# A change to a kernel

A Trainium2 kernel in Tile. Each change is traced through the code before it is run; then its result is given, and at the end why.

## The inputs

From the reference program:

~~~python
D_MODEL = 1024
BATCH = 1
SEQ = 256
DEPTH = 2
CTX_LEN = 256
GRID_W = 64
HEAD_DIM = 64
N_MOD = 9
D_FF = 2816
EPS = 1e-6
NEG_INF = -1e30
NA_HEADS = 4
NA_WIN_H_MAX = 8
NA_WIN_W = 16
NA_QCB = 16
NA_KCB = 32
NA_WIDTH = NA_HEADS * HEAD_DIM
POOL_WINDOWS = (2, 4, 8, 16)
POOL_GROUPS = 4
POOL_WIDTH = 256
POOL_GC = POOL_WIDTH // POOL_GROUPS
GQA_Q_HEADS = 8
GQA_KV_HEADS = 2
GQA_GROUP = GQA_Q_HEADS // GQA_KV_HEADS
GQA_QB = 128
GQA_Q_WIDTH = GQA_Q_HEADS * HEAD_DIM
GQA_KV_WIDTH = GQA_KV_HEADS * HEAD_DIM
ROPE_THETA = 10000.0
OFF_A_Q = 0
OFF_A_K = OFF_A_Q + NA_WIDTH
OFF_A_V = OFF_A_K + NA_WIDTH
OFF_B_U = OFF_A_V + NA_WIDTH
OFF_C_Q = OFF_B_U + POOL_WIDTH
OFF_C_K = OFF_C_Q + GQA_Q_WIDTH
OFF_C_V = OFF_C_K + GQA_KV_WIDTH
D_IN = OFF_C_V + GQA_KV_WIDTH
D_MIX = NA_WIDTH + POOL_WIDTH + GQA_Q_WIDTH
kernel_name = 'hybrid_na_pool_gqa_macaron_dit'
_drawn_inputs = setup_inputs
def setup_inputs(seed: int = 0) -> dict:
    key = jax.random.key(seed)
    ks = jax.random.split(key, 20)
    nrm = jax.random.normal
    f32 = jnp.float32
    return {
        'x': nrm(ks[0], (BATCH, SEQ, D_MODEL), f32),
        'c': nrm(ks[1], (BATCH, D_MODEL), f32),
        'ctx': nrm(ks[2], (BATCH, CTX_LEN, D_MODEL), f32),
        'c_ctx': nrm(ks[3], (D_MODEL,), f32),
        'w_ada': nrm(ks[4], (DEPTH, D_MODEL, N_MOD * D_MODEL), f32) * D_MODEL ** -0.5,
        'b_ada': nrm(ks[5], (DEPTH, N_MOD * D_MODEL), f32) * 0.02,
        'norm_g': 1.0 + 0.05 * nrm(ks[6], (DEPTH, 3, D_MODEL), f32),
        'ffn1_up': nrm(ks[7], (DEPTH, D_MODEL, 2 * D_FF), f32) * D_MODEL ** -0.5,
        'ffn1_down': nrm(ks[8], (DEPTH, D_FF, D_MODEL), f32) * D_FF ** -0.5,
        'ffn2_up': nrm(ks[9], (DEPTH, D_MODEL, 2 * D_FF), f32) * D_MODEL ** -0.5,
        'ffn2_down': nrm(ks[10], (DEPTH, D_FF, D_MODEL), f32) * D_FF ** -0.5,
        'w_in': nrm(ks[11], (DEPTH, D_MODEL, D_IN), f32) * D_MODEL ** -0.5,
        'w_out': nrm(ks[12], (DEPTH, D_MIX, D_MODEL), f32) * D_MIX ** -0.5,
        'na_rpb': nrm(ks[13], (DEPTH, NA_HEADS, 2 * NA_WIN_H_MAX - 1, 2 * NA_WIN_W - 1), f32) * 0.1,
        'pool_w': nrm(ks[14], (DEPTH, POOL_GROUPS, POOL_GC, POOL_GC), f32) * POOL_GC ** -0.5,
        'pool_scale': 1.0 + 0.1 * nrm(ks[15], (DEPTH, POOL_WIDTH), f32),
        'q_norm_g': 1.0 + 0.05 * nrm(ks[16], (DEPTH, HEAD_DIM), f32),
        'k_norm_g': 1.0 + 0.05 * nrm(ks[17], (DEPTH, HEAD_DIM), f32),
        'final_g': 1.0 + 0.05 * nrm(ks[18], (D_MODEL,), f32),
    }
def setup_inputs(seed=0):
    import zlib
    import numpy as np
    out = dict(_drawn_inputs(seed))
    spreads = {}
    factors = {'na_rpb': 8.0, 'q_norm_g': 8.0, 'k_norm_g': 8.0}
    for name, (base, spread) in spreads.items():
        noise = np.random.default_rng([zlib.crc32(name.encode()), seed]).standard_normal(out[name].shape)
        drawn = base * np.exp(spread * noise) if base else spread * noise
        out[name] = __import__('jax').numpy.asarray(drawn.astype(out[name].dtype))
    for name, factor in factors.items():
        out[name] = (out[name] * factor).astype(out[name].dtype)
    return out
~~~

## The kernel

This version passes the check below. Parts that the changes do not touch are left out, as marked.

~~~python
from contextlib import ExitStack
import numpy as np
import concourse.bass as bass
import concourse.tile as tile
from concourse import mybir
from concourse._compat import with_exitstack
F32 = mybir.dt.float32
F32R = mybir.dt.float32r
I32 = mybir.dt.int32
AF = mybir.ActivationFunctionType
ALU = mybir.AluOpType
AX = mybir.AxisListType
D = 1024
KD = 8
TX = 256
NT = 512
DFF = 2816
NEG = -1.0e30
EPS = 1e-6
RSQRT_MAGIC = 1597463007.0 - 4194304.0
FPARTS = [(0, 8), (8, 6), (14, 8)]
RAW_BUFS = 3
T2K = 10
W_BUFS = 7
# ... lines 25 to 33 left out
):
    nc = tc.nc
    PSUM = bass.MemoryType.PSUM
    const = ctx.enter_context(tc.tile_pool(name="const", bufs=1))
    rawp = ctx.enter_context(tc.tile_pool(name="rawp", bufs=RAW_BUFS))
    wp = ctx.enter_context(tc.tile_pool(name="wp", bufs=W_BUFS))
    actp = ctx.enter_context(tc.tile_pool(name="actp", bufs=2))
    tmp = ctx.enter_context(tc.tile_pool(name="tmp", bufs=3))
    small = ctx.enter_context(tc.tile_pool(name="small", bufs=3))
    dramp = ctx.enter_context(tc.tile_pool(name="dramp", bufs=1, space=bass.MemoryType.DRAM))
    ps_mm = ctx.enter_context(tc.tile_pool(name="ps_mm", bufs=5, space=PSUM))
    ps_aux = ctx.enter_context(tc.tile_pool(name="ps_aux", bufs=2, space=PSUM))
    ps_ada = ctx.enter_context(tc.tile_pool(name="ps_ada", bufs=1, space=PSUM))
    PE, ACT, DVE, POOL, SP = nc.tensor, nc.scalar, nc.vector, nc.gpsimd, nc.sync
    hT = const.tile([128, KD, NT], F32, name="hT")
    ident = const.tile([128, 128], F32, name="ident")
    rot = const.tile([128, 128], F32, name="rot")
    rope = const.tile([128, 2, TX], F32, name="rope")
    mask = const.tile([128, 64], mybir.dt.uint32, name="mask")
    ones = const.tile([128, 1], F32, name="ones")
    hind = const.tile([128, 2], F32, name="hind")
    colsA = const.tile([128, 112], F32, name="colsA")
    colsB = const.tile([128, 112], F32, name="colsB")
    sc = const.tile([128, KD, 32], F32, name="sc")
    modT = const.tile([128, 144, 2], F32, name="modT")
    gsc = const.tile([128, 6, KD, 2], F32, name="gsc")
    hgt = const.tile([128, 4, KD, 2], F32, name="hgt")
    bm = const.tile([128, 2048], F32, name="bm")
    edge = const.tile([128, 2, 4, 8], F32, name="edge")
    pwbd = const.tile([128, 2, 128], F32, name="pwbd")
    def mm_bank(dt=F32):
        return ps_mm.tile([128, 512], dt, tag="mm", name="mm")
    def aux_bank():
        return ps_aux.tile([128, 512], F32, tag="aux", name="aux")
    pending = []
    clock = [0.0]
    def later(us, fn):
        pending.append([clock[0] + us, fn])
    def tick(us):
        clock[0] += us
        while True:
            ready = [p for p in pending if p[0] <= clock[0]]
            if not ready:
                return
            p = min(ready, key=lambda q: q[0])
            pending.remove(p)
            p[1]()
    def flush():
        while pending:
            p = min(pending, key=lambda q: q[0])
            pending.remove(p)
            p[1]()
# ... lines 86 to 88 left out
    def add_main(src3, shape, splits):
        stream.append(("main", src3, shape, splits))
    def add_ada(g, k):
        stream.append(("ada", g, k))
    def emit_load():
        item = stream[st["load"]]
        raw = rawp.tile([128, 2048], F32, tag="raw", name="raw")
# ... lines 96 to 116 left out
    raw_wants = []
    def loads():
        while raw_wants and st["raws"] < RAW_BUFS:
            st["raws"] += 1
            raw_wants.pop(0)()
        while st["load"] < len(stream) and st["raws"] < RAW_BUFS:
            emit_load()
    ada_ps = {}
    def ada_quantum(g, k, raw):
        if k == 0:
            ada_ps[g] = ps_ada.tile([128, 512], F32, tag="ada", name="ada")
        ps = ada_ps[g]
        for j in range(4):
            PE.matmul(out=ps[32 * j:32 * j + 32, :], lhsT=sc[:, k, :], rhs=raw[:, j * 512:(j + 1) * 512],
                      start=(k == 0), stop=(k == KD - 1))
        st["raws"] -= 1
        loads()
        if k == KD - 1:
            ada_finish(g)
    def ada_finish(g):
        ps = ada_ps.pop(g)
        sb = tmp.tile([128, 512], F32, tag="t2k", bufs=T2K, name="adasb")
        ACT.copy(out=sb, in_=ps)
        def fin():
# ... lines 141 to 144 left out
            for half in range(2):
                m = 2 * g + half
                l, mod = divmod(m, 9)
                bsrc = colsA[:, mod * 8:mod * 8 + 8] if l == 0 else colsB[:, mod * 8:mod * 8 + 8]
                for s in range(2):
                    DVE.tensor_tensor(
# ... lines 151 to 155 left out
                derived(l, mod)
        later(1.0, fin) if g else fin()
    def derived(l, mod):
        sl = modT[:, l * 72 + mod * 8:l * 72 + mod * 8 + 8, :]
        i = mod // 3
        if mod % 3 == 1:
            o = 72 + i * 8
            DVE.scalar_tensor_tensor(
                out=gsc[:, l * 3 + i], in0=sl, scalar=1.0,
                in1=(colsB if l else colsA)[:, o:o + 8, None].to_broadcast([128, 8, 2]), op0=ALU.add, op1=ALU.mult)
        elif mod in (2, 8):
            DVE.tensor_scalar(out=hgt[:, l * 2 + (mod == 8)], in0=sl, scalar1=0.5, scalar2=None, op0=ALU.mult)
    def next_main(force=False):
        while (force or not st.get("hold")) and st["split"] < len(stream) and stream[st["split"]][0] == "ada" and ("raw", st["split"]) in slots:
            _, g, k = stream[st["split"]]
            raw = slots.pop(("raw", st["split"]))
            later(0.0, lambda g=g, k=k, raw=raw: ada_quantum(g, k, raw))
            st["split"] += 1
        return ("raw", st["split"]) in slots and stream[st["split"]][0] == "main"
    def run_ada():
        i = st["split"]
        if i < len(stream) and stream[i][0] == "ada" and st.get("sub", 0) == 0 and ("raw", i) in slots:
            _, g, k = stream[i]
            st["split"] += 1
            ada_quantum(g, k, slots.pop(("raw", i)))
            tick(0.93)
            return True
        return False
    def emit_split():
        if not next_main(True):
            tick(0.0)
            assert next_main(True)
        i, j = st["split"], st.get("sub", 0)
        _, src, shape, splits = stream[i]
        raw = slots[("raw", i)]
        a, b = shape
        v = raw[:, 0:a * b].rearrange("p (a b) -> p a b", a=a)
        sl = splits[j](v)
        n0, n1 = sl.shape[1], sl.shape[2]
        w = wp.tile([128, 2, 1024], F32R, tag="w", name="w")
        wh = w[:, 0, 0:n0 * n1].rearrange("p (a b) -> p a b", a=n0)
        wl = w[:, 1, 0:n0 * n1].rearrange("p (a b) -> p a b", a=n0)
        ACT.copy(out=wh, in_=sl)
        DVE.tensor_tensor(out=wl, in0=sl, in1=wh.bitcast(F32), op=ALU.subtract)
        slots[("w", st["nslot"])] = (wh, wl)
        st["nslot"] += 1
        st["out"] += 1
        j += 1
        if j == len(splits):
            slots.pop(("raw", i))
            st["raws"] -= 1
            i, j = i + 1, 0
            loads()
        st["split"], st["sub"] = i, j
    st["nslot"] = 0
    st["take"] = 0
    st["look"] = W_BUFS - 1
    def pump():
        while st["out"] < st["look"] and next_main():
            emit_split()
    def take():
        while st["nslot"] <= st["take"]:
            emit_split()
        s = slots.pop(("w", st["take"]))
        st["take"] += 1
        return s
    def done(n=1):
        st["out"] -= n
        pump()
    MM = {512: 0.2138, 256: 0.1079}
    def mm3(ps, pairs, n, start, stop):
        last = len(pairs) - 1
        for i, ((wh, wl), (ah, al)) in enumerate(pairs):
            PE.matmul(out=ps, lhsT=wh, rhs=ah, start=start and i == 0, stop=False)
            PE.matmul(out=ps, lhsT=wh, rhs=al, start=False, stop=False)
            PE.matmul(out=ps, lhsT=wl, rhs=ah, start=False, stop=stop and i == last)
            tick(3 * MM[n])
    def wcol(slot, k, j):
        return slot[0][:, k, j * 128:(j + 1) * 128], slot[1][:, k, j * 128:(j + 1) * 128]
    def acol(a, k, lo, hi):
        return a[:, 0, k, lo:hi], a[:, 1, k, lo:hi]
    accs = {}
    adds = []
    def acc_chunk(vs, k):
        lo, hi = vs[0] * TX, vs[-1] * TX + TX
        if k == 0:
            if 0 in vs:
                accs["sum"] = tmp.tile([128, NT], F32, tag="acc", bufs=1, name="acc")
            for v in vs:
                accs[v] = [accs["sum"][:, v * TX:v * TX + TX]]
            ACT.activation(out=accs["sum"][:, lo:hi], in_=hT[:, k, lo:hi], func=AF.Square)
            return
        sq = tmp.tile([128, NT], F32, tag="t2k", bufs=T2K, name="sq")[:, 0:hi - lo]
        ACT.activation(out=sq, in_=hT[:, k, lo:hi], func=AF.Square)
        if k == KD - 1:
            for v in vs:
                accs[v].append(sq[:, v * TX - lo:v * TX - lo + TX])
        else:
            acc = accs["sum"]
            adds.append(lambda: DVE.tensor_tensor(out=acc[:, lo:hi], in0=acc[:, lo:hi], in1=sq, op=ALU.add))
            later(0.9, lambda: adds and adds.pop(0)())
    def rsqrt(ps, n, scale):
        vv = small.tile([128, 40], F32, tag="rs_v", name="rs_v")[:, 0:n]
        y = small.tile([128, 40], F32, tag="rs_y", name="rs_y")[:, 0:n]
        t = small.tile([128, 40], F32, tag="rs_t", name="rs_t")[:, 0:n]
        DVE.tensor_scalar(out=vv, in0=ps, scalar1=0.5 * scale, scalar2=0.5 * EPS, op0=ALU.mult, op1=ALU.add)
        DVE.tensor_scalar(out=y.bitcast(I32), in0=vv.bitcast(I32), scalar1=-0.5, scalar2=RSQRT_MAGIC, op0=ALU.mult, op1=ALU.add)
        for _ in range(3):
# ... lines 264 to 266 left out
            else:
                DVE.tensor_tensor(out=t, in0=y, in1=y, op=ALU.mult)
                DVE.tensor_tensor(out=t, in0=t, in1=vv, op=ALU.mult)
            DVE.scalar_tensor_tensor(out=y, in0=t, scalar=1.5, in1=y, op0=ALU.subtract, op1=ALU.mult, reverse0=True)
        return y
    rstds = {}
    def stat(v):
        while adds:
            adds.pop(0)()
        ps = aux_bank()
        terms = accs[v]
        for tb in range(2):
            for i, s in enumerate(terms):
                PE.matmul(out=ps[:, tb:tb + 1], lhsT=s[:, tb * 128:(tb + 1) * 128], rhs=ones, start=(i == 0), stop=(i == len(terms) - 1))
        rstds[v] = rsqrt(ps[:, 0:2], 2, 1.0 / D)
    def spread(v):
        rb = aux_bank()
        for tb in range(2):
            PE.matmul(out=rb[:, tb * 128:(tb + 1) * 128], lhsT=rstds[v][:, tb:tb + 1].to_broadcast([128, 128]), rhs=ident, start=True, stop=True)
        return rb
    def apply(v, i, a, pace=0.0, rb=None):
        rb = rb or spread(v)
        cols = slice(v * TX, v * TX + TX)
        l, n = divmod(i, 3)
        ts = {}
        def low(k):
            ah, al = acol(a, k, v * TX, v * TX + TX)
            sh = modT[:, l * 72 + 3 * n * 8 + k, v:v + 1]
            DVE.scalar_tensor_tensor(out=al, in0=ts.pop(k), scalar=sh, in1=ah.bitcast(F32), op0=ALU.add, op1=ALU.subtract)
        def step(k):
            if k < KD:
                t = ts[k] = tmp.tile([128, TX], F32, tag="nt", bufs=3, name="nt")
                DVE.scalar_tensor_tensor(out=t, in0=hT[:, k, cols], scalar=gsc[:, i, k, v:v + 1], in1=rb[:, 0:TX], op0=ALU.mult, op1=ALU.mult)
                ACT.activation(out=acol(a, k, v * TX, v * TX + TX)[0], in_=t, func=AF.Identity, bias=modT[:, l * 72 + 3 * n * 8 + k, v:v + 1])
            if k:
                low(k - 1)
        nxt = [0]
        def upto(k):
            while nxt[0] <= min(k, KD):
                nxt[0] += 1
                step(nxt[0] - 1)
        for k in range(KD + 1):
            if pace and k:
                later(pace * k, lambda k=k: upto(k))
            else:
                upto(k)
        return upto
    def act_tile(dt=F32R):
        t = actp.tile([128, 8192], dt, tag="act", name="act")
        return t.rearrange("p (s k t) -> p s k t", s=2, k=KD)
    def resid(ps, k, v, gate):
        cols = slice(v * TX, v * TX + TX)
        DVE.scalar_tensor_tensor(out=hT[:, k, cols], in0=ps, scalar=gate[:, k, v:v + 1], in1=hT[:, k, cols], op0=ALU.mult, op1=ALU.add)
    def halves(both):
        return (0, 1) if both else (0,)
    def proj_out(src, kl, ppair, gate, both, final, after):
        n = NT if both else TX
        nsl = KD // ppair
        for i in range(nsl - 2 if final else nsl):
            s = take()
            pss = [mm_bank() for _ in range(ppair)]
            for k in range(kl):
                for j in range(ppair):
                    mm3(pss[j][:, 0:n], [(wcol(s, k, j), src(k, 0, n))], n, k == 0, k == kl - 1)
            for j in range(ppair):
                for v in halves(both):
                    resid(pss[j][:, v * TX:v * TX + TX], ppair * i + j, v, gate)
                if final:
                    acc_chunk(halves(both), ppair * i + j)
            done()
        if not final:
            return
        sl = [take() for _ in range(2)]
        for v in halves(both):
            for i in range(2):
                for j in range(ppair):
                    ch = ppair * (nsl - 2 + i) + j
                    ps = mm_bank()
                    mm3(ps[:, 0:TX], [(wcol(sl[i], k, j), src(k, v * TX, v * TX + TX)) for k in range(kl)], TX, True, True)
                    resid(ps[:, 0:TX], ch, v, gate)
                    acc_chunk((v,), ch)
            after(v)
        st["out"] -= 2
        later(6.0, pump)
    def boundary(i):
        a = {}
        did = {}
        def go(v):
            if ("go", v) not in did:
                st_(v)
                did["go", v] = True
                if "t" not in a:
                    a["t"] = act_tile()
                did[v] = apply(v, i, a["t"], 0.8)
        def st_(v):
            if ("st", v) not in did:
                did["st", v] = True
                stat(v)
        def after(v):
            later(1.4, lambda: st_(v))
            later(3.5, lambda: go(v))
        def need(v, k):
            go(v)
            did[v](k + 1)
        a["need"] = need
        return a, after
    def by_halves(sl, a, both, evac, slot_order=False):
        for v in halves(both):
            pss = [mm_bank(), mm_bank()]
            order = [(k, j, b) for k in range(KD) for j in range(2) for b in range(2)]
            if slot_order:
                order.sort(key=lambda o: (o[1], o[0]))
            for k, j, b in order:
                a["need"](v, k)
                mm3(pss[b][:, j * TX:(j + 1) * TX], [(wcol(sl[b][j], k, 0), acol(a["t"], k, v * TX, v * TX + TX))], TX, k == 0 and j == 0, k == KD - 1 and j == 1)
            evac(v, pss)
        done(4)
    def up_evac(pa, pb, g, m, nm, lo, hi):
        shp = "p (m t) -> p m t"
        n = nm * (hi - lo)
        s = tmp.tile([128, 512], F32, tag="t2k", bufs=T2K, name="sil")
        u = tmp.tile([128, 512], F32, tag="t2k", bufs=T2K, name="gf")
        ACT.activation(out=s[:, 0:n], in_=pa[:, 0:n], func=AF.Silu)
        def rest():
            DVE.tensor_tensor(out=u[:, 0:n], in0=s[:, 0:n], in1=pb[:, 0:n], op=ALU.mult)
            uv = u[:, 0:n].rearrange(shp, m=nm)
            gh, gl = g[:, 0, m:m + nm, lo:hi], g[:, 1, m:m + nm, lo:hi]
            ACT.copy(out=gh, in_=uv)
            DVE.tensor_tensor(out=gl, in0=uv, in1=gh.bitcast(F32), op=ALU.subtract)
        return rest
    def ffn(a, gate, both, after, split_first, prep=None):
        n = NT if both else TX
        for pi, (f0, nf) in enumerate(FPARTS):
            if pi == 1 and prep:
                prep()
            g = act_tile()
            m = 0
            if pi == 0 and split_first:
                sl = [take() for _ in range(4)]
                by_halves((sl[0::2], sl[1::2]), a, both, lambda v, pss: up_evac(pss[0], pss[1], g, 0, 2, v * TX, v * TX + TX)(), a.get("first", False))
                m = 2
            while m < nf:
                pa, pb = mm_bank(), mm_bank()
                s = take()
                mm3(pa[:, 0:n], [(wcol(s, k, 0), acol(a["t"], k, 0, n)) for k in range(KD)], n, True, True)
                rest = up_evac(pa, pb, g, m, 1, 0, n)
                done()
                s = take()
                mm3(pb[:, 0:n], [(wcol(s, k, 0), acol(a["t"], k, 0, n)) for k in range(KD)], n, True, True)
                rest()
                done()
                m += 1
            proj_out(lambda k, lo, hi, g=g: acol(g, k, lo, hi), nf, 1, gate, both, pi == 2, after)
    def ffn_stream(up, down, ada=(), first=False):
        ada = list(ada)
        c0 = lambda v: v[:, :, 0:128]
        c1 = lambda v: v[:, :, 128:256]
        def fill():
            if ada:
                add_ada(*ada.pop(0))
        for f0, nf in FPARTS:
            for m in range(0, nf, 2):
                f = (f0 + m) * 128
                for j in range(2):
                    fj = f + j * 128
                    srcs = [up[:, o + fj:o + fj + 128].rearrange("(k p) f -> p k f", p=128) for o in (0, DFF)]
                    add_main(srcs, (KD, 256), [c0, c1])
                    if first and m + j == 0:
                        continue
                    fill()
                    if first and m + j == 5:
                        fill()
            first = False
            for dp in range(4):
                add_main(down[f0 * 128:(f0 + nf) * 128, dp * 256:(dp + 1) * 256].rearrange("(k p) d -> p k d", p=128), (nf, 256), [c0, c1])
        while ada:
            fill()
    def attn_stream(l, ada=()):
        ada = list(ada)
        w = w_in[l]
        c0 = lambda v: v[:, :, 0:128]
        c1 = lambda v: v[:, :, 128:256]
        k0 = lambda v: v[:, 0:4, :]
        k1 = lambda v: v[:, 4:8, :]
        def blk(lo):
            return w[:, lo:lo + 256].rearrange("(k p) f -> p k f", p=128)
        def fill():
            if ada:
                add_ada(*ada.pop(0))
        add_main(blk(256), (KD, 256), [c0, c1])
        add_main(blk(1536), (KD, 256), [c0, c1])
        add_main(blk(0), (KD, 256), [c0, c1])
        add_main(blk(512), (KD, 256), [k0, k1])
        add_main(blk(768), (KD, 256), [k0, k1])
        for j in range(2):
            srcs = [w[:, 1024 + t * 256 + j * 128:1024 + t * 256 + j * 128 + 128].rearrange("(k p) f -> p k f", p=128) for t in range(2)]
            cc = [lambda v, i=i: v.rearrange("p k (t c) -> p (k t) c", t=2)[:, :, i * 64:(i + 1) * 64] for i in range(2)]
            add_main(srcs, (KD, 256), cc)
        for part in range(2):
            for dq in range(2):
                for _ in range((0, 4, len(ada), 0)[2 * part + dq]):
                    fill()
                src = w_out[l][part * 512:(part + 1) * 512, dq * 512:(dq + 1) * 512].rearrange("(k p) d -> p k d", p=128)
                add_main(src, (4, 512), [lambda v: v[:, :, 0:256], lambda v: v[:, :, 256:512]])
    def attn_prep(l):
        if l == 0:
            ACT.dma_start(out=mask, in_=k_mask)
            ACT.dma_start(out=rot, in_=k_rot)
            ACT.dma_start(out=edge, in_=k_edge)
            ACT.dma_start(out=rope, in_=k_rope.rearrange("s p t -> p s t"))
        POOL.memset(bm, NEG)
        POOL.memset(pwbd, 0.0)
        for g in range(4):
            p0 = 64 * (g % 2)
            POOL.dma_start(out=pwbd[p0:p0 + 64, g // 2, p0:p0 + 64], in_=pool_w[l, g])
        tab = dramp.tile([4, 64, 465], F32, tag="tab", name="tab")
        POOL.dma_start(out=tab, in_=bass.AP(tensor=na_rpb.tensor, offset=l * 4 * 465, ap=[[465, 4], [0, 64], [1, 465]]))
        def go():
            braw = rawp.tile([128, 2048], F32, tag="raw", name="braw")
# ... lines 486 to 490 left out
            def ready():
                DVE.copy_predicated(
                    out=bm.rearrange("p (t k) -> p t k", k=64),
                    mask=mask[:, None, :].to_broadcast([128, 32, 64]),
                    data=braw.rearrange("p (t k) -> p t k", k=64))
                st["raws"] -= 1
                loads()
            later(15.0, ready)
        raw_wants.append(go)
    qng = lambda l: colsB[:, 108 + l:109 + l]
    kng = lambda l: colsB[:, 110 + l:111 + l]
    def attention(l, a, both):
# ... lines 503 to 505 left out
        B = actp.tile([128, 8192], F32, tag="act", name="qkv")
        o0 = [0]
        def carve(n, pat, **kw):
            r = B[:, o0[0]:o0[0] + n].rearrange(pat, **kw)
            o0[0] += n
            return r
# ... lines 512 to 519 left out
        A = a["t"]
        bmv = bm.rearrange("p (t h k) -> p t h k", t=2, h=4)
        O = [None]
        sl = [take() for _ in range(4)]
        def rotate(q, n):
            rp = aux_bank()
            rv = rp[:, 0:n * TX].rearrange("p (c t) -> p c t", c=n)
            for i in range(n):
                PE.matmul(out=rv[:, i, :], lhsT=rot, rhs=q[:, i, :], start=True, stop=True)
            t = tmp.tile([128, 512], F32, tag="t2k", bufs=T2K, name="rot_t")
            tv = t[:, 0:n * TX].rearrange("p (c t) -> p c t", c=n)
            DVE.tensor_tensor(out=tv, in0=rv, in1=rope[:, 1:2, :].to_broadcast([128, n, TX]), op=ALU.mult)
            POOL.tensor_tensor(out=q, in0=q, in1=rope[:, 0:1, :].to_broadcast([128, n, TX]), op=ALU.mult)
            def add():
                DVE.tensor_tensor(out=q, in0=q, in1=tv, op=ALU.add)
            later(1.5, add)
        ksq = tmp.tile([128, 512], F32, tag="t2k", bufs=T2K, name="ksq")
        def k_post():
            pst = aux_bank()
            for tb in range(4):
                PE.matmul(out=pst[:, tb * 2:tb * 2 + 2], lhsT=ksq[:, tb * 128:(tb + 1) * 128], rhs=hind, start=True, stop=True)
            rk = rsqrt(pst[:, 0:8], 8, 1.0 / 64)
            rotate(kc[:, 0:TX].rearrange("p (c t) -> p c t", c=1), 1)
            def fin():
                rb = aux_bank()
                for tb in range(4):
                    for g in range(2):
                        PE.matmul(out=rb[64 * g:64 * g + 64, tb * 128:(tb + 1) * 128], lhsT=rk[:, 2 * tb + g:2 * tb + g + 1].to_broadcast([128, 64]), rhs=ident, start=True, stop=True)
                DVE.tensor_tensor(out=kc, in0=kc, in1=rb, op=ALU.mult)
                vt = aux_bank()
                for tb in range(4):
                    PE.transpose(vt[:, tb * 128:(tb + 1) * 128], vcT[:, tb * 128:(tb + 1) * 128], ident)
                ACT.copy(out=vc.rearrange("p b f -> p (b f)"), in_=vt)
            later(4.0, fin)
        def evac_k(v, pss):
            lo, hi = v * TX, v * TX + TX
            ACT.copy(out=ka[:, :, lo:hi], in_=pss[0].rearrange("p (c t) -> p c t", c=2))
            ACT.activation(out=kc[:, lo:hi], in_=pss[1][:, 0:TX], func=AF.Copy, scale=kng(l))
            ACT.activation(out=ksq[:, lo:hi], in_=pss[1][:, 0:TX], func=AF.Square)
            ACT.copy(out=vcT[:, lo:hi], in_=pss[1][:, TX:NT])
        by_halves((sl[0:2], sl[2:4]), a, True, evac_k)
        later(2.5, k_post)
        for j in range(2):
            s = take()
            ps = mm_bank()
            mm3(ps[:, 0:nx], [(wcol(s, k, 0), acol(A, k, 0, nx)) for k in range(KD)], nx, True, True)
            ACT.activation(out=qa[:, j, 0:nx], in_=ps[:, 0:nx], func=AF.Copy, scale=0.125)
            done()
        def token_major(dst, n):
            s0, s1 = take(), take()
            for tb in range(n):
                ps = mm_bank()
                for k in range(KD):
                    s = s0 if k < 4 else s1
                    mm3(ps[:, 0:TX], [(acol(A, k, tb * 128, tb * 128 + 128), (s[0][:, k % 4, :], s[1][:, k % 4, :]))], TX, k == 0, k == KD - 1)
                    if k % 4 == 3:
                        yield
                (ACT.copy if tb % 2 else DVE.tensor_copy)(out=dst[:, tb, :], in_=ps[:, 0:TX])
            done(2)
        for _ in token_major(va, 4):
            pass
        pmd = [tmp.tile([128, 512], F32, tag="t2k", bufs=T2K, name="pmd") for _ in range(2)]
        for b in range(2):
            ACT.dma_start(out=pmd[b].rearrange("p (g t) -> p g t", g=4), in_=k_pool[b])
        rq8 = small.tile([128, 40], F32, tag="rq8", bufs=1, name="rq8")
        PT = {}
        def rows(kind, h):
            if kind == "na":
                return 64 * (h % 2), qa[:, h // 2], ka[:, h // 2]
            return 64 * (h // 4), qc[:, h % 4], kc
        def scores(br, kind, hs, t):
            S = [mm_bank() for _ in hs]
            for tt in ((t,) if br == "x" else (0, 1)):
                for i, h in enumerate(hs):
                    p0, q, k = rows(kind, h)
                    q0 = tt * 128 + (0 if br == "x" else TX)
                    PE.matmul(out=S[i] if br == "x" else S[i][:, tt * TX:(tt + 1) * TX], lhsT=q[p0:p0 + 64, q0:q0 + 128],
                              rhs=k[p0:p0 + 64, (0 if br == "x" else TX):NT], start=True, stop=True)
            tick(1.7)
            return [soft(br, kind, h, t, S[i]) for i, h in enumerate(hs)]
        def soft(br, kind, h, t, S):
            n = 1 if br == "x" else 2
            w = 512 // n
            nm = small.tile([128, 8], F32, tag="nm", bufs=6, name="nm")
            P = tmp.tile([128, 512], F32, tag="t2k", bufs=T2K, name="P")
            if br == "x" and kind == "na":
                DVE.tensor_tensor(out=S[:, 0:TX], in0=S[:, 0:TX], in1=bmv[:, t, h, :], op=ALU.add)
            DVE.tensor_reduce(out=nm[:, 0:n], in_=S.rearrange("p (n k) -> p n k", n=n), axis=AX.X, op=ALU.max, negate=True)
            rq = None
            if kind == "gqa":
                rq = rq8[:, t * 8 + h:t * 8 + h + 1] if br == "x" else rq8[:, 16 + h:16 + h + 9:8]
                DVE.tensor_tensor(out=nm[:, 0:n], in0=nm[:, 0:n], in1=rq, op=ALU.mult)
            for i in range(n):
                kw = dict(scale=rq[:, i:i + 1]) if rq is not None else {}
                ACT.activation(out=P[:, i * w:(i + 1) * w], in_=S[:, i * w:(i + 1) * w], func=AF.Exp, bias=nm[:, i:i + 1], accum_out=nm[:, 2 + i:3 + i], **kw)
            def norm():
                DVE.reciprocal(out=nm[:, 4:4 + n], in_=nm[:, 2:2 + n])
                for i in range(n):
                    DVE.tensor_scalar(out=P[:, i * w:(i + 1) * w], in0=P[:, i * w:(i + 1) * w], scalar1=nm[:, 4 + i:5 + i], scalar2=None, op0=ALU.mult)
            return P, norm
        def flip(br, kind, hs, t, Ps):
            nkb = 4 if br == "x" else 2
            for h, (P, _) in zip(hs, Ps):
                key = (br, kind, h // 2)
                if key not in PT:
                    PT[key] = [wp.tile([128, 2, nkb, TX], F32, tag="w", name="PT"), 0]
                pt = PT[key][0]
                tp = aux_bank()
                if br == "x":
                    for kb in range(4):
                        PE.transpose(tp[:, kb * 128:(kb + 1) * 128], P[:, kb * 128:(kb + 1) * 128], ident)
                    dst, src = pt[:, h % 2, :, t * 128:(t + 1) * 128], tp.rearrange("p (b t) -> p b t", b=4)
                else:
                    for kb in range(2):
                        for tt in range(2):
                            PE.transpose(tp[:, kb * TX + tt * 128:kb * TX + (tt + 1) * 128], P[:, tt * TX + kb * 128:tt * TX + (kb + 1) * 128], ident)
                    dst, src = pt[:, h % 2].rearrange("p b t -> p (b t)"), tp
                tick(0.45)
                ACT.copy(out=dst, in_=src)
                PT[key][1] += 1
                if PT[key][1] == nkb:
                    if O[0] is None:
                        ready.append(key)
                    else:
                        later(0.9, lambda key=key: pv(*key))
        ready = []
        def pv(br, kind, hp):
# ... lines 647 to 650 left out
            for kb in range(nkb):
                for i in range(2):
                    h = 2 * hp + i
                    vv, f0 = (va, h * 64) if kind == "na" else (vc, (h // 4) * 64)
                    PE.matmul(out=ps[64 * i:64 * i + 64, 0:TX], lhsT=vv[:, kb + 2 * v, f0:f0 + 64], rhs=pt[:, i, kb, :], start=(kb == 0), stop=(kb == nkb - 1))
            tick(0.43 * nkb)
            ch = hp if kind == "na" else 4 + hp
            oh, ol = acol(O[0], ch, v * TX, v * TX + TX)
            ACT.copy(out=oh, in_=ps[:, 0:TX])
            DVE.tensor_tensor(out=ol, in0=ps[:, 0:TX], in1=oh.bitcast(F32), op=ALU.subtract)
        def run(jobs, fill):
            prev = None
            for job in jobs + [None]:
                cur = (job, scores(*job)) if job else None
                fill()
                if prev:
                    for _, norm in prev[1]:
                        norm()
                    fill()
                    flip(*prev[0], prev[1])
                prev = cur
        qst = []
        def rest_in():
            yield from token_major(u, nb)
            qst.append(ps_ada.tile([128, 512], F32, tag="ada", name="qst") if False else mm_bank())
            for j in range(2):
                sl = [take(), take()]
                for i in range(2):
# ... lines 679 to 681 left out
                    for k in range(KD):
                        mm3(ps[:, 0:nx], [((wq[0][:, k], wq[1][:, k]), acol(A, k, 0, nx))], nx, k == 0, k == KD - 1)
                        if k % 2 == 1 and k < KD - 1:
                            yield
                    done()
                    ACT.activation(out=qc[:, cchunk, 0:nx], in_=ps[:, 0:nx], func=AF.Copy, scale=qng(l))
                    sq = tmp.tile([128, 512], F32, tag="t2k", bufs=T2K, name="qsq")
                    ACT.activation(out=sq[:, 0:nx], in_=ps[:, 0:nx], func=AF.Square)
                    def qstat(sq=sq, cchunk=cchunk):
                        for tb in range(nb):
                            o = tb * 8 + cchunk
                            PE.matmul(out=qst[0][:, o:o + 5:4], lhsT=sq[:, tb * 128:(tb + 1) * 128], rhs=hind, start=True, stop=True)
                    later(3.0, qstat)
                    yield
                later(3.0, lambda j=j: rotate(qc[:, 2 * j:2 * j + 2, 0:TX], 2))
        gate = modT[:, l * 72 + 40:l * 72 + 48, :]
        def rest_out():
            for i in range(4):
                s = take()
                for j in range(2):
                    ps = mm_bank()
                    for k in range(4):
                        mm3(ps[:, 0:nx], [(wcol(s, k, j), acol(O[0], k, 0, nx))], nx, k == 0, k == 3)
                        if k % 2 == 1:
                            yield
                    for v in halves(both):
                        resid(ps[:, v * TX:v * TX + TX], 2 * i + j, v, gate)
                done()
        def pooled(v):
            ps = mm_bank()
            pv_ = ps.rearrange("p (c t) -> p c t", c=2)
            for g in range(4):
# ... lines 714 to 716 left out
                for tb in range(2):
                    PE.matmul(out=o[:, tb * 128:(tb + 1) * 128], lhsT=ug[tb], rhs=pmd[tb][:, g * 128:(g + 1) * 128], start=(g < 2 and tb == 0), stop=False)
                PE.matmul(out=o[:, 128:136], lhsT=ug[0], rhs=edge[:, 0, g, :], start=False, stop=False)
                PE.matmul(out=o[:, 120:128], lhsT=ug[1], rhs=edge[:, 1, g, :], start=False, stop=(g >= 2))
            tick(1.7)
            y = tmp.tile([128, 512], F32, tag="t2k", bufs=T2K, name="y")
            ACT.copy(out=y, in_=ps)
            def fin():
                ps2 = mm_bank()
                for ch in range(2):
                    PE.matmul(out=ps2[:, ch * TX:(ch + 1) * TX], lhsT=pwbd[:, ch, :], rhs=y[:, ch * TX:(ch + 1) * TX], start=True, stop=True)
                for ch in range(2):
                    s = colsB[:, 104 + 2 * l + ch:105 + 2 * l + ch]
                    oh, ol = acol(O[0], 2 + ch, v * TX, v * TX + TX)
                    ACT.activation(out=oh, in_=ps2[:, ch * TX:(ch + 1) * TX], func=AF.Copy, scale=s)
                    DVE.scalar_tensor_tensor(out=ol, in0=ps2[:, ch * TX:(ch + 1) * TX], scalar=s, in1=oh.bitcast(F32), op0=ALU.mult, op1=ALU.subtract)
            later(1.5, fin)
        def steps(gen, us):
            t0 = clock[0]
            while clock[0] < t0 + us:
                if next(gen, "end") == "end":
                    return
        st["look"] = W_BUFS - 3
        st["hold"] = True
        gen = rest_in()
        run([("x", "na", (2 * hp, 2 * hp + 1), t) for hp in range(2) for t in range(2)], lambda: steps(gen, 2.6))
        for _ in gen:
            pass
        st["look"] = 2
        O[0] = act_tile()
        def rq_ready():
            rq = rsqrt(qst[0][:, 0:nb * 8], nb * 8, 1.0 / 64)
            DVE.tensor_scalar(out=rq8[:, 0:nb * 8], in0=rq, scalar1=0.125, scalar2=None, op0=ALU.mult)
        later(3.5, rq_ready)
        for key in ready:
            pv(*key)
        pooled(0)
        if both:
            run([("c", "na", (2 * hp, 2 * hp + 1), 0) for hp in range(2)], lambda: None)
            pooled(1)
        tick(2.0)
        gen = rest_out()
        started = [0]
        def fill():
            started[0] += 1
            if started[0] % 2 and started[0] > 2 or not run_ada():
                steps(gen, 1.2)
            pump()
        jobs = [("x", "gqa", (c4, c4 + 4), t) for c4 in range(4) for t in range(2)]
        if both:
            jobs += [("c", "gqa", (c4, c4 + 4), 0) for c4 in range(4)]
        run(jobs, fill)
        for _ in gen:
            pass
        flush()
        st["hold"] = False
        st["look"] = W_BUFS - 1
        pump()
        return O[0]
    def w_out_phase(l, O, both, after):
        gate = modT[:, l * 72 + 40:l * 72 + 48, :]
        proj_out(lambda k, lo, hi: acol(O, 4 + k, lo, hi), 4, 2, gate, both, True, after)
    ada_all = [[(g, k) for k in range(KD)] for g in range(9)]
    for q in ada_all[0]:
        add_ada(*q)
    ffn_stream(ffn1_up[0], ffn1_down[0], ada_all[1] + ada_all[2], True)
    attn_stream(0, ada_all[3])
    ffn_stream(ffn2_up[0], ffn2_down[0], ada_all[4] + ada_all[5])
    ffn_stream(ffn1_up[1], ffn1_down[1], ada_all[6] + ada_all[7])
    attn_stream(1, ada_all[8])
    ffn_stream(ffn2_up[1], ffn2_down[1])
    with tc.manual_schedule():
        rowsA = tmp.tile([128, 512], F32, tag="t2k", bufs=T2K, name="rowsA")[:, 0:128]
        rowsB = tmp.tile([128, 512], F32, tag="t2k", bufs=T2K, name="rowsB")[:, 0:128]
        r128 = lambda ap: ap.rearrange("(r f) -> r f", f=128)
        SP.dma_start(out=rowsA[96:104, :], in_=r128(c[0]))
        ACT.dma_start(out=rowsA[104:112, :], in_=r128(c_ctx))
        SP.dma_start(out=ident, in_=k_ident)
        ACT.dma_start(out=rowsA[0:72, :], in_=r128(b_ada[0]))
        POOL.dma_start(out=rowsA[72:96, :], in_=norm_g[0].rearrange("n (r f) -> (n r) f", f=128))
        xin = actp.tile([128, 8192], F32, tag="act", name="xin")
        xv = xin[:, 0:4096].rearrange("p (b d) -> p b d", b=4)
        for b in range(2):
            SP.dma_start(out=xv[:, b, :], in_=x[0, b * 128:(b + 1) * 128, :])
        DVE.memset(ones, 1.0)
        DVE.memset(hind, 0.0)
        DVE.memset(hind[0:64, 0:1], 1.0)
        DVE.memset(hind[64:128, 1:2], 1.0)
        DVE.memset(sc, 0.0)
        loads()
        ACT.dma_start(out=rowsB[0:72, :], in_=r128(b_ada[1]))
        ACT.dma_start(out=rowsB[72:96, :], in_=norm_g[1].rearrange("n (r f) -> (n r) f", f=128))
        ACT.dma_start(out=rowsB[96:104, :], in_=r128(final_g))
        ACT.dma_start(out=rowsB[104:108, :], in_=pool_scale.rearrange("l (r f) -> (l r) f", f=128))
        for i in range(2):
            ACT.dma_start(out=rowsB[108:110, i * 64:(i + 1) * 64], in_=q_norm_g)
            ACT.dma_start(out=rowsB[110:112, i * 64:(i + 1) * 64], in_=k_norm_g)
        pa = aux_bank()
        PE.transpose(pa[:, 0:112], rowsA[0:112, :], ident[0:112, 0:112])
        DVE.tensor_copy(out=colsA, in_=pa[:, 0:112])
        for i in range(2):
            ACT.activation(out=sc[:, :, i], in_=colsA[:, 96 + 8 * i:104 + 8 * i], func=AF.Silu)
        def load_pair(v, k2):
            ps = mm_bank()
            for j in range(2):
                for b in range(2):
                    PE.transpose(ps[:, j * TX + b * 128:j * TX + (b + 1) * 128], xv[:, 2 * v + b, (2 * k2 + j) * 128:(2 * k2 + j + 1) * 128], ident)
            dst = hT[:, 2 * k2:2 * k2 + 2, v * TX:v * TX + TX]
            DVE.tensor_copy(out=dst, in_=ps.rearrange("p (c t) -> p c t", c=2))
            sq = tmp.tile([128, 512], F32, tag="t2k", bufs=T2K, name="sq0")
            ACT.activation(out=sq.rearrange("p (c t) -> p c t", c=2), in_=dst, func=AF.Square)
            if k2 in (0, 3):
                accs.setdefault(v, []).extend([sq[:, 0:TX], sq[:, TX:NT]])
                accs["pair"] = accs["pair"] if k2 else sq
            else:
                acc = accs["pair"]
                DVE.tensor_tensor(out=acc, in0=acc, in1=sq, op=ALU.add)
        def first_ada(n):
            for _ in range(n):
                _, g, k = stream[st["split"]]
                raw = slots.pop(("raw", st["split"]))
                st["split"] += 1
                ada_quantum(g, k, raw)
        for k2 in range(4):
            load_pair(0, k2)
        first_ada(3)
        stat(0)
        first_ada(2)
        pb = aux_bank()
        PE.transpose(pb[:, 0:112], rowsB[0:112, :], ident[0:112, 0:112])
        DVE.tensor_copy(out=colsB, in_=pb[:, 0:112])
        rb0 = spread(0)
        first_ada(3)
        for b in range(2):
            SP.dma_start(out=xv[:, 2 + b, :], in_=ctx_in[0, b * 128:(b + 1) * 128, :])
        a = {"t": act_tile(), "first": True}
        st["look"] = 2
        pump()
        ups = {0: apply(0, 0, a["t"], 0.0, rb0)}
        def more(n):
            st["look"] = n
            pump()
        later(1.0, lambda: more(W_BUFS - 1))
        def ctx_half():
            for k2 in range(4):
                load_pair(1, k2)
            later(3.0, lambda: stat(1))
        def ctx_apply():
            if 1 not in ups:
                ups[1] = apply(1, 0, a["t"], 0.0)
        def need(v, k):
            if v:
                ctx_apply()
            ups[v](k + 1)
        a["need"] = need
        later(4.0, ctx_half)
        later(9.0, ctx_apply)
        for l in range(2):
            both = l == 0
            nxt, after = boundary(3 * l + 1)
            ffn(a, hgt[:, 2 * l], True, after, True, lambda l=l: attn_prep(l))
            O = attention(l, nxt, both)
            nxt2, after2 = boundary(3 * l + 2)
            w_out_phase(l, O, both, after2)
            if not both:
                flush()
            if l == 0:
                a, after3 = boundary(3)
                ffn(nxt2, hgt[:, 1], True, after3, True)
            else:
                ffn(nxt2, hgt[:, 3], False, lambda v: None, True)
        flush()
        stat(0)
        rf = rstds[0]
        res = actp.tile([128, 8192], F32, tag="act", name="res")
        rv = res[:, 0:2048].rearrange("p (b d) -> p b d", b=2)
        gv = res[:, 2048:4096].rearrange("p (k t) -> p k t", k=KD)
        for k in range(KD):
            ACT.activation(out=gv[:, k, :], in_=hT[:, k, 0:TX], func=AF.Copy, scale=colsB[:, 96 + k:97 + k])
        for hd in range(2):
            for b in range(2):
                ps = mm_bank()
                for j in range(4):
                    PE.transpose(ps[:, j * 128:(j + 1) * 128], gv[:, 4 * hd + j, b * 128:(b + 1) * 128], ident)
                DVE.tensor_scalar(out=rv[:, b, hd * 512:(hd + 1) * 512], in0=ps, scalar1=rf[:, b:b + 1], scalar2=None, op0=ALU.mult)
                SP.dma_start(out=out[0, b * 128:(b + 1) * 128, hd * 512:(hd + 1) * 512], in_=rv[:, b, hd * 512:(hd + 1) * 512])
def _constants():
    ident = np.eye(128, dtype=np.float32)
    rot = np.zeros((128, 128), np.float32)
    for f in range(128):
        i = f % 32
        if i < 16:
            rot[f + 16, f] = -1.0
        else:
            rot[f - 16, f] = 1.0
    pos = np.arange(256)
    inv = (np.float32(10000.0) ** (-np.arange(0, 32, 2, dtype=np.float32) / np.float32(32))).astype(np.float32)
    ar = (pos // 64).astype(np.float32)[:, None] * inv[None]
    ac = (pos % 64).astype(np.float32)[:, None] * inv[None]
# ... lines 916 to 929 left out
    edge = np.stack([pool[0:128, :, 128:136], pool[128:256, :, 120:128]], axis=1)
    return {"k_ident": ident, "k_rot": rot, "k_rope": rope, "k_mask": mask, "k_pool": np.ascontiguousarray(blocks), "k_edge": np.ascontiguousarray(edge)}
_INS = ['x', 'c', 'ctx', 'c_ctx', 'w_ada', 'b_ada', 'norm_g', 'ffn1_up', 'ffn1_down', 'ffn2_up', 'ffn2_down',
        'w_in', 'w_out', 'na_rpb', 'pool_w', 'pool_scale', 'q_norm_g', 'k_norm_g', 'final_g']
_CONST = ['k_ident', 'k_rot', 'k_rope', 'k_mask', 'k_pool', 'k_edge']
_OUTS = [((1, 256, 1024), 'float32')]
def kernel(**inputs):
# ... lines 937 to 941 left out
    for name in _INS + _CONST:
        a = np.ascontiguousarray(inputs[name] if name in inputs else consts[name])
        arrays[f"in_{name}_dram"] = a
        args.append(nc.dram_tensor(f"in_{name}_dram", a.shape, mybir.dt.from_np(a.dtype), kind="ExternalInput").ap())
    for i, (shape, dtype) in enumerate(_OUTS):
        dt = mybir.dt.from_np(np.dtype(dtype))
        args.append(nc.dram_tensor(f"out_{i}_dram", shape, dt, kind="ExternalOutput").ap())
# ... lines 949 to 954 left out
~~~

## The check

Each version is built for the chip and then run in the instruction-level simulator with its race detector on. The run must end, and the outputs must be finite and agree with the reference within bounds. A version can fail by a data race, a semaphore race, a deadlock, NaN or inf, wrong values, a read of memory that it has not written, or a refusal by the build. The simulator fills memory that was never written with NaN and refuses most reads of bytes that still belong to an earlier tile. Tile gives a tile its slot at its first write; tiles of one tag take their slots in the order in which the code first writes them, while other ready work may be reordered; a deadlock over slots is found when the kernel is built.

## Change 1, to the kernel above

~~~diff
--- before.py
+++ after.py
@@ -431,10 +431,8 @@
                     fj = f + j * 128
                     srcs = [up[:, o + fj:o + fj + 128].rearrange("(k p) f -> p k f", p=128) for o in (0, DFF)]
                     add_main(srcs, (KD, 256), [c0, c1])
+                    fill()
                     if first and m + j == 0:
-                        continue
-                    fill()
-                    if first and m + j == 5:
                         fill()
             first = False
             for dp in range(4):
@@ -777,9 +775,9 @@
         gate = modT[:, l * 72 + 40:l * 72 + 48, :]
         proj_out(lambda k, lo, hi: acol(O, 4 + k, lo, hi), 4, 2, gate, both, True, after)
     ada_all = [[(g, k) for k in range(KD)] for g in range(9)]
-    for q in ada_all[0]:
+    for q in ada_all[0][0:6]:
         add_ada(*q)
-    ffn_stream(ffn1_up[0], ffn1_down[0], ada_all[1] + ada_all[2], True)
+    ffn_stream(ffn1_up[0], ffn1_down[0], ada_all[0][6:8] + ada_all[1] + ada_all[2], True)
     attn_stream(0, ada_all[3])
     ffn_stream(ffn2_up[0], ffn2_down[0], ada_all[4] + ada_all[5])
     ffn_stream(ffn1_up[1], ffn1_down[1], ada_all[6] + ada_all[7])
@@ -796,14 +794,19 @@
         POOL.dma_start(out=rowsA[72:96, :], in_=norm_g[0].rearrange("n (r f) -> (n r) f", f=128))
         xin = actp.tile([128, 8192], F32, tag="act", name="xin")
         xv = xin[:, 0:4096].rearrange("p (b d) -> p b d", b=4)
-        for b in range(2):
-            SP.dma_start(out=xv[:, b, :], in_=x[0, b * 128:(b + 1) * 128, :])
+        loads()
+        for b in range(4):
+            SP.dma_start(out=xv[:, b, :], in_=(x, ctx_in)[b // 2][0, b % 2 * 128:(b % 2 + 1) * 128, :])
         DVE.memset(ones, 1.0)
         DVE.memset(hind, 0.0)
         DVE.memset(hind[0:64, 0:1], 1.0)
         DVE.memset(hind[64:128, 1:2], 1.0)
         DVE.memset(sc, 0.0)
-        loads()
+        pa = aux_bank()
+        PE.transpose(pa[:, 0:112], rowsA[0:112, :], ident[0:112, 0:112])
+        DVE.tensor_copy(out=colsA, in_=pa[:, 0:112])
+        for i in range(2):
+            ACT.activation(out=sc[:, :, i], in_=colsA[:, 96 + 8 * i:104 + 8 * i], func=AF.Silu)
         ACT.dma_start(out=rowsB[0:72, :], in_=r128(b_ada[1]))
         ACT.dma_start(out=rowsB[72:96, :], in_=norm_g[1].rearrange("n (r f) -> (n r) f", f=128))
         ACT.dma_start(out=rowsB[96:104, :], in_=r128(final_g))
@@ -811,11 +814,6 @@
         for i in range(2):
             ACT.dma_start(out=rowsB[108:110, i * 64:(i + 1) * 64], in_=q_norm_g)
             ACT.dma_start(out=rowsB[110:112, i * 64:(i + 1) * 64], in_=k_norm_g)
-        pa = aux_bank()
-        PE.transpose(pa[:, 0:112], rowsA[0:112, :], ident[0:112, 0:112])
-        DVE.tensor_copy(out=colsA, in_=pa[:, 0:112])
-        for i in range(2):
-            ACT.activation(out=sc[:, :, i], in_=colsA[:, 96 + 8 * i:104 + 8 * i], func=AF.Silu)
         def load_pair(v, k2):
             ps = mm_bank()
             for j in range(2):
@@ -837,40 +835,39 @@
                 raw = slots.pop(("raw", st["split"]))
                 st["split"] += 1
                 ada_quantum(g, k, raw)
+        first_ada(3)
         for k2 in range(4):
             load_pair(0, k2)
-        first_ada(3)
+        first_ada(1)
         stat(0)
-        first_ada(2)
+        for k2 in range(4):
+            load_pair(1, k2)
+        first_ada(1)
+        stat(1)
         pb = aux_bank()
         PE.transpose(pb[:, 0:112], rowsB[0:112, :], ident[0:112, 0:112])
         DVE.tensor_copy(out=colsB, in_=pb[:, 0:112])
-        rb0 = spread(0)
-        first_ada(3)
-        for b in range(2):
-            SP.dma_start(out=xv[:, 2 + b, :], in_=ctx_in[0, b * 128:(b + 1) * 128, :])
+        first_ada(1)
         a = {"t": act_tile(), "first": True}
         st["look"] = 2
-        pump()
+        emit_split()
+        emit_split()
+        rb0 = spread(0)
+        first_ada(2)
         ups = {0: apply(0, 0, a["t"], 0.0, rb0)}
         def more(n):
             st["look"] = n
             pump()
         later(1.0, lambda: more(W_BUFS - 1))
-        def ctx_half():
-            for k2 in range(4):
-                load_pair(1, k2)
-            later(3.0, lambda: stat(1))
         def ctx_apply():
             if 1 not in ups:
-                ups[1] = apply(1, 0, a["t"], 0.0)
+                ups[1] = apply(1, 0, a["t"], 0.8)
         def need(v, k):
             if v:
                 ctx_apply()
             ups[v](k + 1)
         a["need"] = need
-        later(4.0, ctx_half)
-        later(9.0, ctx_apply)
+        later(4.0, ctx_apply)
         for l in range(2):
             both = l == 0
             nxt, after = boundary(3 * l + 1)
~~~

### Trace

1. Hunks in order.
- `ffn_stream`: `fill()` now follows every up main, and a second `fill()` follows the first one. The `continue` and the extra fill at `m + j == 5` go. This alters the order of `stream`.
- Stream construction: `ada_all[0][0:6]` goes first. (0,6) and (0,7) head the ada list of the first `ffn_stream`.
- Input loads: `loads()` moves ahead of the x loads, and the ctx halves of `xv` load in the same loop (tags raw, act).
- `colsA` and `sc`: the transpose into an aux bank and the Silu move ahead of the `rowsB` DMAs.
- Prologue: `first_ada` counts become 3, 1, 1, 1, 2. `load_pair(1, ...)` and `stat(1)` become inline. Two `emit_split()` replace `pump()`, and `spread(0)` moves later (tags mm, aux, t2k, w, ada).
- `ctx_apply`: pace 0.8, scheduled at 4.0. `ctx_half` goes.

2. Input loads. `(x, ctx_in)[b // 2][0, b % 2 * 128:(b % 2 + 1) * 128, :]` gives x rows 0-127 and 128-255 for b=0,1, then the same ctx rows for b=2,3, into `xv[:, b, :]`. `load_pair(1, k2)` reads `xv[:, 2 + b, ...]`. The writers match the readers, and both are in SBUF. The body of `emit_load` is partly left out. The three initial raw loads touch only fresh raw tiles.

3. `sc`. Is it memset before the Silu writes? `DVE.memset(sc, 0.0)` precedes `ACT.activation(out=sc[:, :, i], ...)`, and `rowsA` and `ident` have their DMAs earlier in the text. The first `ada_quantum` comes later. The dependencies are on named tiles, which Tile tracks, so this closes.

4. Does the prologue find each raw in `slots`? The stream is now idx 0-5 ada(0,0..5), 6 main, 7 ada(0,6), 8 ada(0,7), 9 main, 10 ada(1,0). The initial `loads()` fetches 0,1,2. Each quantum does `st["raws"] -= 1; loads()`, so three quanta bring in 3,4,5, and the next three bring in 6,7,8. `split` is then 6, a main that is loaded, so `emit_split` passes `next_main(True)`. Its second call pops raw 6, loads 9 and leaves `split` at 7. `first_ada(2)` pops 7 and 8. k=7 reaches `ada_finish(0)`, whose `fin()` is immediate, before `apply(0, 0, ...)` reads `gsc` and `modT`. No KeyError and no failed assert.

5. Tag t2k, 10 slots: rowsA, rowsB, then eight `sq0`, which makes exactly 10. The eleventh, `adasb`, wants the slot of rowsA, whose last reader (the `pa` transpose) is earlier in the text. There is no cycle. `accs["pair"]` is reset at k2=0 of each half, and `stat(0)` comes before `load_pair(1, 0)`, so the sums stay apart.

6. Tag aux, 2 slots: pa, stat 0, stat 1, pb, rb0. Each of the first four is read out at once. rb0 is held until `apply(0...)`; part of `fin` is left out, but the earlier text had the same sequence of rb0, `ada_finish(0)`, apply. Later the rb of `ctx_apply` is held while its steps are paced, and by_halves with v=1 forces them through `ups[v](k + 1)`. `ups[1]` is the returned `upto`, so `low(k)` is written before the matmul that needs it. Single users of the other slot release themselves. Nothing sticks there.

7. Now the new stream order against the readers of modulation values. Which group feeds the first gate? `ada_finish` uses `m = 2 * g + half`, so g=1 gives m=2,3. For l=0, mod=2, `derived` runs `DVE.tensor_scalar(out=hgt[:, l * 2 + (mod == 8)], ...)`, which is `hgt[:, 0]`. The first FFN is called with `hgt[:, 2 * l]` = `hgt[:, 0]`, and `proj_out` runs after each FPART, so part 0 already reads it in `resid`: `scalar=gate[:, k, v:v + 1]`.

8. Is group 1 finished before the part 0 down-projection? Fills in part 0 (nf=8, m=0,2,4,6, j=0,1, eight mains):
- Old: none after main 0, one after each of mains 1-7, one more at m + j == 5. That is 8, exactly (1,0)..(1,7), all before the down mains.
- New: main 0 gives two, (0,6) and (0,7). Mains 1-7 give one each, (1,0)..(1,6). Total 9, where 10 are needed.

So (1,7) is left over. The indices are: part 0 up mains with their adas at 6..22, the four down mains at 23..26, the first up main of part 1 at 27, ada(1,7) at 28.

9. Could lookahead run (1,7) early enough? `next_main` takes an ada item only when `st["split"]` reaches it, so 23..27 must be fully split first. Part 0's up phase uses 16 slots. Down slots are 17-18 (idx 23), 19-20 (24), 21-22 (25), 23-24 (26), and idx 27 is 25-26. `pump` stops at `st["out"] < st["look"]` with look = 6. `take` emits only when its own slot is missing. At the first resid, 16 slots are done, so at most 22 have been emitted, ending inside idx 25. Index 28 needs slot 26 emitted, hence at least 20 done, that is, after down steps i=0..3 have each run `resid`. In addition `fin` waits behind `later(1.0, fin)`. The elapsed clock makes no difference, since the bound counts slots.

10. Does anything else write `hgt[:, 0]` earlier? `hgt` is a const tile. Its only writer is `derived`, for mod 2 and 8; group 0 covers mod 0 and 1 only. No memset of `hgt` is printed. The left-out lines of `fin` hold the evacuation of a finished group, and `fin` for group 1 cannot run before `ada_finish(1)`, which is called at k == 7. So at i=0 of part 0, `resid(pss[0][...], 0, 0, hgt[:, 0])` takes as a per-partition scalar bytes that nothing has written, and Tile derives dependencies from earlier accesses in the traced text, so no later write can be awaited.

11. Remaining places. Group 2 (mods 4, 5) shifts by one item or so. The fills total 23 against 18 items, so group 2 still ends before part 2's down mains. Group 1's mod 3 is needed only at the attention boundary. Tag w: look = 6 against 7 slots, unchanged.

12. Weighing. The prologue moves hold up. The certain fault is the count of fills: ada(1,7) lands after the first steps of the part 0 down-projection, so the gate column is read before its first write, on every schedule, at the very first residual update. No printed line before that point fails. The read of an unwritten tile is expected to be reported as such; a NaN spreading through `hT` is the lesser alternative, a complaint or deadlock at build over a tile without a slot a further one.

Verdict before the run: it reads memory that it has not written, or goes out of bounds (chance of passing: 3 in 100).

### Result

The version read memory that it had not written, or went out of bounds.

~~~text
RuntimeError: Attempt to read data for sbuf tensor hgt_96 (id: 18) accessed memory that's uninitialized
~~~

## Trying a fix

Steps 7 to 10 found this fault: the message's `hgt_96` (id: 18) is the gate tile of step 10, and step 8 counts 9 fills where 10 are needed. A repair must supply one more `fill()` in part 0; main 5, the deleted place, restores the old spacing.

~~~diff
--- before.py
+++ after.py
@@ -433,5 +433,5 @@
                     add_main(srcs, (KD, 256), [c0, c1])
                     fill()
-                    if first and m + j == 0:
+                    if first and m + j in (0, 5):
                         fill()
             first = False
~~~

Part 0 now takes ten items, so ada(1,7) follows main 7 and precedes the down mains; the first down step ticks about 5.1, past `later(1.0, fin)`, before `resid`. From main 1 onward the order equals the passing kernel's, with eight items left for later parts. Two adas in a row after main 5 were there before. The residual risk is a hidden race or slot fault from the reordered prologue or the 0.8 pace, which seems small. Chance of passing: 88 in 100.

The patched version passed the check.

The run confirms that the tenth fill suffices; no run tested the prologue hunks alone, and the patched version was not run on a chip. The word "must" above is too strict: one item of group 0 put back ahead of the first main, with the prologue's counts to match, would leave nine items for the nine fills (not run). The patch cures the fault, since the gate's writer is again issued before its first reader. It gives up one part of the change, the removal of the extra fill at main 5. The early input loads, the split of group 0 and the pace of 0.8 stay.

## Why change 1 failed

The deciding rule comes from the code and from Tile: a read is ordered only after writes traced before it, and the place of an ada item in `stream` decides when its write is traced. Before the change, all of group 0 stood ahead of the first main, and part 0's fills matched group 1 exactly. That the read was this `resid` is likely, since the message gives no instruction. A chip would be harmed too, because the residual would be scaled by stale bytes (not run).

The trace in hindsight. Steps 8 to 10 decided it, and a recount of their fills and indices agrees.

Step 9 has one slip: "ending inside idx 25". Slots 21-22 are the whole of idx 25, so 22 emitted slots end at its end; index 28 stays out of reach.

Steps 2, 6 and 10 touch the left-out parts of `emit_load` and `fin` and say so. The first result settles step 12's doubt between an unwritten read, NaN and a build refusal. The pass of the patched version agrees with its view that the prologue moves hold up.

To carry over. When work items are moved into a list that is drained by a fixed number of fill calls, recount the fills before each consumer against the items it needs, and check whether lookahead can reach a leftover item in time.
